# A change to a kernel

A Trainium2 kernel in Tile. Each change is traced through the code before it is run; then its result is given, and at the end why.

## The inputs

From the reference program:

~~~python
D_MODEL = 1024
BATCH = 1
SEQ = 512
DEPTH = 2
SSM_GROUP = 16
N_GROUPS = D_MODEL // SSM_GROUP
SSM_STATE = 64
N_HEADS = 16
HEAD_DIM = D_MODEL // N_HEADS
ATTN_DIM = N_HEADS * HEAD_DIM
D_FF = 4 * D_MODEL
Q_BLOCK = 128
N_A_LAYERS = DEPTH // 2
N_B_LAYERS = DEPTH - N_A_LAYERS
RMS_EPS = 1e-6
DT_MIN = 1e-3
DT_MAX = 1e-1
DEPTH_2 = 1
MEM_LEN = 256
DIFF_HEADS = 8
DIFF_HEAD_DIM = 64
DIFF_V_DIM = 2 * DIFF_HEAD_DIM
DIFF_QK_WIDTH = DIFF_HEADS * 2 * DIFF_HEAD_DIM
DIFF_WIDTH = DIFF_HEADS * DIFF_V_DIM
CONV_WIDTH = D_MODEL
CONV_K = 3
MEM_HEADS = 4
MEM_HEAD_DIM = 256
MEM_WIDTH = MEM_HEADS * MEM_HEAD_DIM
N_BRANCH = 3
D_FF_2 = 4 * D_MODEL
NORM_EPS = 1e-6
MASK_VALUE = -1e30
SPLIT_SIZES = (DIFF_QK_WIDTH, DIFF_QK_WIDTH, DIFF_WIDTH, 3 * CONV_WIDTH, MEM_WIDTH, N_BRANCH * D_MODEL)
SPLIT_POINTS = tuple(int(v) for v in np.cumsum(SPLIT_SIZES)[:-1])
PROJ_WIDTH = int(sum(SPLIT_SIZES))
_drawn_inputs = setup_inputs
def setup_inputs(seed=0):
    out = dict(first_inputs(seed))
    for name, value in second_inputs(seed + 1).items():
        if name != "x":
            out[name + "_2"] = value
    return out
def setup_inputs(seed=0):
    import zlib
    import numpy as np
    out = dict(_drawn_inputs(seed))
    spreads = {}
    factors = {'ssm_a_re': 64.0,
     'norm_mem_g_2': 8.0,
     'q_norm_g_2': 6.577,
     'k_norm_g_2': 6.163,
     'lam_k1_2': 2.997,
     'lam_q2_2': 24.141,
     'lam_k2_2': 64.0,
     'subln_g_2': 11.855,
     'mq_norm_g_2': 8.0,
     'mk_norm_g_2': 8.0,
     'norm_mlp_g_2': 3.802}
    for name, (base, spread) in spreads.items():
        noise = np.random.default_rng([zlib.crc32(name.encode()), seed]).standard_normal(out[name].shape)
        drawn = base * np.exp(spread * noise) if base else spread * noise
        out[name] = __import__('jax').numpy.asarray(drawn.astype(out[name].dtype))
    for name, factor in factors.items():
        out[name] = (out[name] * factor).astype(out[name].dtype)
    return out
~~~

## The kernel

This version passes the check below. Parts that the changes do not touch are left out, as marked.

~~~python
import math
from contextlib import ExitStack
import numpy as np
import concourse.bass as bass
import concourse.tile as tile
from concourse import mybir
F32 = mybir.dt.float32
F32R = mybir.dt.float32r
I32 = mybir.dt.int32
AF = mybir.ActivationFunctionType
ALU = mybir.AluOpType
AX = mybir.AxisListType
P = 128
S = 512
# ... lines 15 to 18 left out
MAGIC = 12582912.0
LAM_INIT = 0.8 - 0.6 * math.exp(-0.3 * 0)
AHEAD = 2
UBUFS = 10
SQ = (0, 1, 2, 3)
WH = (3, 5, 7)
WO = (4, 6, 8)
NT = (1, 2, 3, 5, 7)
# ... lines 27 to 32 stand in the diff
WB = 16
ME = ("PE", "Activation")
TB = 75 - WB
WE = {"1": 1, "2": 0, "3": 1, "4": 1, "a11": 0, "s1": 0, "a12": 0, "s2": 0, "a22": 0, "s4": 0, "s3": 0}
PAIRED = (0, 4, 1, 5, 2, 6, 3, 7)
EM = 0
VX = (0, 0)
DF = (1,)
WL = (1, 1)
FILL = (9, 0, 2, 0, 1, 1, 0, 0, 2, 3, 0, 1, 1, 0, 1, 1, 0, 0, 0, 0, 2, 0, 1, 1, 0, 0, 0, 0, 0, 1, 0, 0, 2, 0, 1, 1, 0, 0, 1, 0, 0, 0, 0, 0, 6, 0, 2, 2, 0, 2, 6, 5, 1, 3)
MULT, ADD, SUB, MAX, MIN = ALU.mult, ALU.add, ALU.subtract, ALU.max, ALU.min
C_MSK, C_SH, C_SF, C_LT, C_HM, C_END = 0, 128, 176, 224, 230, 246
GAINS = ("mlp0", "mlp1", "kv", "mix1", "fin", "mix2", "mlp2", "mem")
G_OFF = {n: 8 * i for i, n in enumerate(GAINS)}
O_QN, O_KN, O_SUB, O_MQ, O_MK, O_BG, O_CW, O_BF, O_END = 64, 65, 66, 67, 69, 71, 95, 119, 120
# ... lines 48 to 72 left out
def layout(**a):
# ... lines 74 to 80 left out
    o["xT"] = c(x.T.reshape(8, P, S).transpose(1, 0, 2))
    o["xU"] = c(x.reshape(64, 8, 64, 16)[:, ::-1].transpose(1, 3, 2, 0).reshape(P, 64, 64))
    o["memT"] = c(f("mem_2")[0].T.reshape(8, P, M).transpose(1, 0, 2))
    def pair(v):
        return v.reshape((32, 2, 64) + v.shape[2:]).transpose(
            (1, 2, 0) + tuple(range(3, 1 + v.ndim))).reshape((P, 32) + v.shape[2:])
    pa = np.empty((P, 3, 32), np.float32)
    pa[:, 0] = pair(np.broadcast_to(f("ssm_log_dt")[0][:, None], (64, 64)))
    pa[:, 1] = pair(f("ssm_a_re")[0])
    pa[:, 2] = pair(f("ssm_a_im")[0])
    o["spA"] = pa
    o["spB"] = np.stack([pair(f("ssm_b_re")[0]), pair(f("ssm_b_im")[0])], axis=1)
    o["spC"] = np.stack([pair(f("ssm_c_re")[0].transpose(0, 2, 1)),
                         pair(f("ssm_c_im")[0].transpose(0, 2, 1))], axis=1)
# ... lines 95 to 101 left out
    pc = np.zeros((P, O_END), np.float32)
    for n, v in zip(GAINS, (f("mlp_norm")[0], f("mlp_norm")[1], f("kv_norm"), f("mix_norm")[1], f("final_norm"),
                            f("norm_mix_g_2")[0], f("norm_mlp_g_2")[0], f("norm_mem_g_2")[0])):
        pc[:, G_OFF[n]:G_OFF[n] + 8] = col(v)
    pc[:, O_QN] = np.tile(f("q_norm_g_2")[0], 2)
    pc[:, O_KN] = np.tile(f("k_norm_g_2")[0], 2)
    pc[:, O_SUB] = f("subln_g_2")[0]
    pc[:, O_MQ:O_MQ + 2] = col(f("mq_norm_g_2")[0])
    pc[:, O_MK:O_MK + 2] = col(f("mk_norm_g_2")[0])
    pc[:, O_BG:O_BG + 24] = col(f("b_gate_2")[0])
    for i in range(3):
        pc[:, O_CW + 8 * i:O_CW + 8 * i + 8] = col(f("conv_w_2")[0][i])
    pc[:, O_BF] = np.tile(f("b_f"), 8)
    o["pcol"] = pc
# ... lines 116 to 120 left out
    def mov(w):
        return c(w.reshape(4, 2, P, 2, S).transpose(3, 0, 2, 1, 4))
    wg = f("ssm_w_glu")[0].reshape(4, 8, 2, 16, 2 * D).transpose(0, 2, 1, 3, 4).reshape(D, 2 * D)
    o["glu"] = stat(wg)
    for l in range(2):
        o[f"w1_{l}"] = stat(f("mlp_w1")[l])
        o[f"w2_{l}"] = stat(f("mlp_w2")[l])
# ... lines 128 to 141 left out
    o["wao"] = stat(f("w_attn_o_2")[0])
    o["wco"] = stat(f("w_conv_o_2")[0])
    o["wmo"] = stat(f("w_mem_o_2")[0])
    o["woo"] = stat(f("w_o_2")[0])
    return o
class Ctx:
# ... lines 148 to 151 left out
        self.wp = self.pool(self.es, "wp", 2)
        self.sm = self.pool(self.es, "sm", 2)
        self.zp = self.pool(self.es, "zp", 16)
# ... lines 155 to 159 left out
    def pool(self, es, n, b, **k):
        return es.enter_context(self.tc.tile_pool(name=n, bufs=b, **k))
# ... lines 162 to 164 left out
    def nm(self, s):
        self.n += 1
        return f"{s}_{self.n}"
    def t(self, s="t", dt=F32):
        return self.tp.tile([P, S], dt, tag="t", name=self.nm(s), bufs=TB - UBUFS)
    def u(self, s="u", dt=F32):
        return self.tp.tile([P, S], dt, tag="u", name=self.nm(s), bufs=UBUFS)
    def x(self, s, dt=F32R):
        return self.zp.tile([P, S], dt, tag="z", name=self.nm(s))
    def ps(self, s="ps"):
        return self.pa.tile([P, S], F32, tag="at", name=self.nm(s))
    def psum(self, bufs, banks=0):
        self.pe_.close()
        self.pa = self.pool(self.pe_, "pa", bufs, space=bass.MemoryType.PSUM, reuse_waits="tile")
        if banks:
            t = [self.pa.tile([P, S], F32, tag=f"bank{i}", name=self.nm("bank"), bufs=1) for i in range(5)]
            self.bank = [(t[2 * i], t[2 * i + 1], t[4][:, 256 * i:256 * i + 256]) for i in range(2)]
    def acc(self, s="acc"):
        return self.pm.tile([P, S], F32, tag="acc", name=self.nm(s))
    def macc(self, s="macc"):
        return self.pq.tile([P, S], F32, tag="mem", name=self.nm(s))
    def load_consts(self):
# ... lines 187 to 193 left out
        self.pc = self.cp.tile([P, O_END], F32, name="pcol")
        self.cr = self.cp.tile([P, 256 + C_LT - C_SH], F32R, name="cstr")
        self.ident_r, self.mask_r, self.sel = self.cr[:, 0:128], self.cr[:, 128:256], self.cr[:, 256:]
    def load_more(self):
        nc = self.nc
        nc.sync.dma_start(self.cst, self.a["cst"])
        nc.scalar.copy(self.ident_r, self.ident)
        nc.scalar.copy(self.mask_r, self.cst[:, C_MSK:C_MSK + 128])
        nc.scalar.copy(self.sel, self.cst[:, C_SH:C_LT])
    def gain(self, n):
        return self.pc[:, G_OFF[n]:G_OFF[n] + 8]
# ... lines 205 to 225 left out
        k, r, acc, xc, sc = mk("ek"), mk("er"), mk("ea"), mk("ex"), mk("es", I32)
# ... lines 227 to 235 left out
        v.scalar_tensor_tensor(out, acc, 1.0, sc.bitcast(F32), ADD, MULT)
    def hilo(self, src, hi, lo):
        self.nc.scalar.copy(hi, src)
        self.nc.vector.tensor_tensor(lo, src, hi.bitcast(F32), SUB)
    def raw(self, ap):
        w = self.wp.tile([P, 8, 128], F32, tag="wraw", name=self.nm("wraw"), bufs=4)
        self.nc.sync.dma_start(w.rearrange("p a b -> p (a b)"), ap.rearrange("p a b -> p (a b)"))
# ... lines 243 to 252 stand in the diff
        o.append(("wf", (0, 0), "kv"))
        v("wv", 1, "kv")
        for m in range(8):
            o.append(("wk", (m, 0), "kv"))
            o.append(("wq", (m, 0), "mix1"))
        o.extend(("wo", (m, 0), None) for m in range(8))
        mlp(1)
        v("wvd", 0, None)
        v("wvd", 1, None)
        win = lambda m: o.append(("win", (m, 0), None))
        proj = [2 * b + i % 2 + 8 * (i // 2) for b in range(4) for i in range(4)] + [56 + m for m in range(8)]
        for n in range(24):
            win(proj[n])
# ... lines 266 to 285 stand in the diff
                for b, y in ((1, 4), (2, 5)):
                    if i >= b and o[i - b][2] == PAIR and (b == 1 or o[i - 1][2] != PAIR):
                        d = y
                self.steps.append((t - d, i, lambda i=i, name=name, idx=idx, x=x: self.parts(i, name, idx, x)))
                t += 4
        self.steps.sort(key=lambda x: x[0])
        self.steps.reverse()
    def parts(self, i, name, idx, gain):
        ap = self.a[name][idx]
        w = self.raw(ap)
        if gain is not None:
            sh = list(ap.shape)
            o = sh[1] * idx[1]
# ... lines 299 to 303 left out
    def narrow(self, w, e):
        hi, lo = (self.hp.tile([P, S], F32R, tag="w", name=self.nm(n), bufs=WB) for n in ("whi", "wlo"))
        x, y = (t.rearrange("p (a b) -> p a b", b=128) for t in (hi, lo))
        self.nc.scalar.copy(x, w)
        e.tensor_tensor(y, w, x.bitcast(F32), SUB)
        return hi, lo
    def combine(self, i, name, idx):
        v, g_ = self.nc.vector, self.nc.gpsimd
        r, q = {}, {}
# ... lines 313 to 321 stand in the diff
                self.nc.scalar.copy(hi, q[key])
                W[n].tensor_tensor(lo, q[key], hi.bitcast(F32), SUB)
            return do
        def sub(n, out, x, y, op=SUB):
            def do():
                if out not in q:
                    q[out] = self.u("ws")
                W[n].tensor_tensor(q[out], q[x], q[y], op)
            return do
        W = {n: (v, g_)[x] for n, x in WE.items()}
        return (load, sub("1", "t", (2, 1), (2, 2), ADD), parts("a11", (1, 1)), parts("s1", "t"), parts("a12", (1, 2)),
                sub("2", "t", "t", (1, 1)), parts("s2", "t"), sub("4", (1, 2), (1, 2), "t"), parts("a22", (2, 2)),
                sub("3", (2, 1), (2, 1), (1, 1)), parts("s4", (1, 2)), parts("s3", (2, 1)))
    def supply(self, t):
        self.now = max(self.now, t)
        while self.steps and self.steps[-1][0] <= self.now:
            self.steps.pop()[2]()
    def weights(self, key):
        assert self.order[self.used] == key, (self.order[self.used], key)
        self.supply(self.at[self.used])
        self.used += 1
        return self.ready.pop(self.used - 1) if key[2] != PAIR else self.ready[self.used - 1]
    def later(self, n, fn):
        self.due.append([n, fn])
    def tick(self):
        now = []
        for d in self.due:
            d[0] -= 1
            if d[0] <= 0:
                now.append(d)
        self.due = [d for d in self.due if d[0] > 0]
        for d in now:
            d[1]()
    def flush(self):
        while self.due:
            self.tick()
    def group(self, name, idx, xs, fold=None, p=None):
        p, run = self.begin(name, idx, xs, fold, p)
        run(0, 8 * len(idx))
        return p
    def begin(self, name, idx, xs, fold=None, p=None):
        pe = self.nc.tensor
        self.tick()
        p = self.acc() if p is None else p
        last = 8 * len(idx) - 1
        w = {}
        def run(k0, k1):
            for i in range(k0, k1):
                if i // 8 not in w:
                    w[i // 8] = self.weights((name, idx[i // 8], fold))
                hi, lo = w[i // 8]
                k = i % 8
                if k and k % 2 == 0:
                    self.supply(self.now + 1)
                xh, xl = xs[0][i], xs[1][i]
                c = slice(128 * (k % 4), 128 * (k % 4) + 128)
                wh, wl = hi[k // 4][:, c], lo[k // 4][:, c]
                pe.matmul(p, wh, xh, start=i == 0, stop=False)
                pe.matmul(p, wh, xl, start=False, stop=False)
                pe.matmul(p, wl, xh, start=False, stop=i == last)
        return p, run
    def tokens(self, name, xs, half, fold=None, each=None):
        pe = self.nc.tensor
        acc = [self.ps("acv") for _ in range(4)]
        for kp in range(4):
            self.tick()
            hi, lo = self.weights((name, (half, kp), fold))
            for kk in range(2):
                k = 2 * kp + kk
                wh, wl = hi[kk], lo[kk]
                for t in range(4):
                    tk = slice(128 * t, 128 * t + 128)
                    xh, xl = xs[0][k][:, tk], xs[1][k][:, tk]
                    pe.matmul(acc[t], xh, wh, start=k == 0, stop=False)
                    pe.matmul(acc[t], xh, wl, start=False, stop=False)
                    pe.matmul(acc[t], xl, wh, start=False, stop=k == 7)
# ... lines 398 to 403 stand in the diff
        acc = [self.u("ssum") for _ in sums]
        sq = [self.u("sq") for _ in range(4)] if sums else None
        for m in range(8):
            a, b = self.x("xh"), self.x("xl")
            if g is None:
                self.hilo(h[m], a, b)
            else:
                s_.activation(a, h[m], AF.Copy, scale=g[:, m:m + 1])
                v.scalar_tensor_tensor(b, h[m], g[:, m:m + 1], a.bitcast(F32), MULT, SUB)
            hi.append(a)
            lo.append(b)
            for i, (f, e) in enumerate(sums):
                q = sq[(len(sums) * m + i) % 4] if m else acc[i]
                s_.activation(q, h[m], AF.Square, scale=1.0 if f is None else f[:, m:m + 1])
                if m:
                    e.tensor_tensor(acc[i], acc[i], q, ADD)
        return (hi, lo), acc
    def halves(self, x, e):
        hi, lo = self.t("sh", F32R), self.t("sl", F32R)
        self.nc.scalar.copy(hi, x)
        e.tensor_tensor(lo, x, hi.bitcast(F32), SUB)
        return hi, lo
    def colsum(self, acc):
        p = self.ps("csum")
        for t in range(4):
            for i, x in enumerate(acc):
# ... lines 430 to 432 left out
    def allsum(self, acc):
        p = self.ps("rbp")
        for i, x in enumerate(acc):
# ... lines 436 to 449 left out
    def bcast(self, dg, name="rb"):
        p = self.allsum(dg)
        rb = self.t(name)
        self.nc.scalar.copy(rb, p)
# ... lines 454 to 459 left out
    def glu(self, x, zs):
        v, s_ = self.nc.vector, self.nc.scalar
        for m in range(8):
            early = self.ps if m < 2 else self.acc
            pg = self.group("glu", [(8 + m, 0)], zs, p=early())
            th = self.t("th")
            s_.activation(th, pg, AF.Tanh, scale=0.5)
            pv = self.group("glu", [(m, 0)], zs, p=early())
            v.scalar_tensor_tensor(th, th, 1.0, pv, ADD, MULT)
            v.scalar_tensor_tensor(x[m], th, 0.5, x[m], MULT, ADD)
        return x
    def mlp(self, h, n, out=None):
        v, s_, g_, pe = self.nc.vector, self.nc.scalar, self.nc.gpsimd, self.nc.tensor
        xs, (sq,) = self.split(h, self.gain(f"mlp{n}"), ((None, EM and g_ or v),))
        R, F, B, wait = {}, {}, {}, []
        L, H = slice(0, 256), slice(256, 512)
        def n0():
            R["q"] = self.halves(sq, g_)
        def n1():
            R["d"] = self.diag(self.rcol(self.colsum(R["q"])))
        def n2():
            R["b"] = self.bcast(R["d"])
            while wait:
                hidden(*wait.pop(0))
        for i, f in zip(NM, (n0, n1, n2)):
            self.later(i, f)
        def cut(src, n, k, o):
            if (n, k) not in B:
                B[n, k] = self.t(n, F32R), self.t(n, F32R)
            a, b = (x[:, 256 * o:256 * o + 256] for x in B[n, k])
            s_.copy(a, src)
            v.tensor_tensor(b, src, a.bitcast(F32), SUB)
            return a, b
        def hidden(src, k, half):
            e = self.t("e")
            v.scalar_tensor_tensor(e, src, 0.0, R["b"], MAX, MULT)
            s_.activation(e, e, AF.Square)
            if not half:
                t = self.u("t1")
                F[k] = e, t
                B[11, k] = cut(e[:, L], "b1t", k, 0)
                v.tensor_tensor(t[:, L], e[:, H], e[:, L], SUB)
                B["t1", k] = cut(t[:, L], "b1t", k, 1)
                return
            e1, t = F.pop(k)
            x, y = self.t("b2", F32R), self.t("b2", F32R)
            self.hilo(e, x, y)
            B[21, k], B[22, k] = (x[:, L], y[:, L]), (x[:, H], y[:, H])
            z = self.u("t2")
            v.tensor_tensor(z[:, L], e[:, H], t[:, L], SUB)
            v.tensor_tensor(z[:, H], e[:, L], z[:, L], SUB)
            x, y = self.t("t24", F32R), self.t("t24", F32R)
            self.hilo(z, x, y)
# ... lines 513 to 538 stand in the diff
                for m in PAIRED:
                    p = self.group(f"w1_{n}", [(8 * c + m, 0)], xs)
                    if "b" in R:
                        hidden(p, m % 4, m // 4)
                    else:
                        u = self.t("u")
# ... lines 545 to 551 stand in the diff
    def scores(self, pairs, s):
        pe = self.nc.tensor
        X, Y, Z = self.bank[s]
        out = [Y[:, 0:128], Z, Y[:, 128:512], X]
        for qb in (1, 3, 0, 2):
            L = 128 * (qb + 1)
            for i, (l, r) in enumerate(pairs):
                pe.matmul(out[qb], l[:, 128 * qb:128 * qb + 128], r[:, 0:L], start=i == 0, stop=False,
                          skip_group_check=True)
            pe.matmul(out[qb][:, L - 128:L], self.ident_r, self.mask_r, start=False, stop=True,
                      skip_group_check=True)
        return out
    def softmax(self, sc, scale=None):
        v, s_ = self.nc.vector, self.nc.scalar
        X, Y, Z = (self.t(n) for n in ("px", "py", "pz"))
        o = [Y[:, 0:128], Z[:, 0:256], Y[:, 128:512], X]
        nm, su, rs = self.small("nm"), self.small("su"), self.small("rs")
        nm2 = nm if scale is None else self.small("nm2")
        for qs in ((1,), (3, 0, 2)) if scale is not None else ((1,), (3,), (0,), (2,)):
            for qb in qs:
                v.tensor_reduce(nm[:, qb:qb + 1], sc[qb], AX.X, MAX, negate=True)
            if scale is not None:
                c = slice(1, 2) if len(qs) == 1 else slice(0, 4)
                v.tensor_tensor(nm2[:, c], nm[:, c], scale[:, c], MULT)
            for qb in qs:
                c = slice(qb, qb + 1)
                s_.activation(o[qb], sc[qb], AF.Exp, bias=nm2[:, c], scale=1.0 if scale is None else scale[:, c],
# ... lines 579 to 581 left out
    def transposed(self, pr, s, z=None):
        pe = self.nc.tensor
        X, Y, Z = self.bank[s]
        Z = Z if z is None else z
        o = [X, Y[:, 0:384], Z, Y[:, 384:512]]
# ... lines 587 to 591 left out
        for p, w in ((X, 512), (Y, 512), (Z, 256)):
            a, b = (self.t(n, F32R)[:, :w] for n in ("ph", "pl"))
            self.hilo(p, a, b)
            hl.append((a, b))
        return [hl[0], tuple(x[:, 0:384] for x in hl[1]), hl[2], tuple(x[:, 384:512] for x in hl[1])]
    def pv(self, o, pt, vh, vl):
        pe = self.nc.tensor
        for kb in range(4):
            ah, al = pt[kb]
            d = o[:, 128 * kb:512]
            pe.matmul(d, vh[kb], ah, start=kb == 0, stop=False, skip_group_check=True)
            pe.matmul(d, vh[kb], al, start=False, stop=False, skip_group_check=True)
            pe.matmul(d, vl[kb], ah, start=False, stop=kb == 3, skip_group_check=True)
    def normed(self, h, rb, g=None):
        v, xs = self.nc.vector, ([], [])
        def each(kp):
            for m in (2 * kp, 2 * kp + 1):
# ... lines 609 to 613 left out
                make = self.x if kp < 3 else lambda s: self.t(s, F32R)
                x, y = make("nh"), make("nl")
                self.hilo(n, x, y)
                xs[0].append(x)
                xs[1].append(y)
        return xs, each
    def token_parts(self, acc, rc):
        v, s_ = self.nc.vector, self.nc.scalar
        vh, vl = [], []
        for t in range(4):
            a, b = self.t("vh", F32R), self.t("vl", F32R)
            s_.activation(a, acc[t], AF.Copy, scale=rc[:, t:t + 1])
# ... lines 626 to 629 left out
    def head_parts(self, acc, rc):
        v, s_ = self.nc.vector, self.nc.scalar
        out = []
        for t in range(4):
            out.append([])
            for i in range(2):
                w = self.t("vhl", F32R)
                hi, lo = (w.rearrange("p (h x d) -> p h x d", x=2, d=64)[:, :, x] for x in range(2))
                src = acc[t][:, 256 * i:256 * i + 256].rearrange("p (h d) -> p h d", d=64)
                s_.activation(hi, src, AF.Copy, scale=rc[:, t:t + 1])
                v.scalar_tensor_tensor(lo, src, rc[:, t:t + 1], hi.bitcast(F32), MULT, SUB)
                out[t].append(w)
        return out
    def pv2(self, o, pt, vs):
        pe = self.nc.tensor
        for kb in range(4):
            ah, al = pt[kb]
            c = slice(128 * kb, 512)
            pe.matmul(o[:, c], vs[kb], ah, start=kb == 0, stop=False, skip_group_check=True)
            pe.matmul(o[0:64, c], vs[kb][:, 0:64], al, start=False, stop=kb == 3, skip_group_check=True)
    def fox(self, h):
        nc, v, s_, g_, pe = self.nc, self.nc.vector, self.nc.scalar, self.nc.gpsimd, self.nc.tensor
        a = self.a
        xs, (sq,) = self.split(h, None, ((None, v),))
# ... lines 654 to 668 left out
        acc = self.tokens("wv", xs, 0, "kv")
# ... lines 670 to 678 left out
        s_.activation(f1, f1, AF.Exp, scale=-1.0)
        s_.activation(f1, f1, AF.Ln, bias=self.ones[:, 0:1])
# ... lines 681 to 685 left out
        L, R = self.t("L"), self.t("R")
# ... lines 687 to 729 left out
        oh, ol, part = [], [], []
# ... lines 731 to 746 left out
        fill = lambda: next(more, None)
# ... lines 748 to 757 left out
        with self.tc.manual_schedule(engines={mybir.EngineType.PE}):
            sf = head(0)
            for n in range(16):
# ... lines 761 to 772 left out
                pv, lo = self.ps("pv"), self.t("olo")
# ... lines 774 to 796 left out
    def square_parts(self, z, fast=False):
        g_ = self.nc.gpsimd
        q, hi, lo = self.t("sq"), self.t("qh", F32R), self.t("ql", F32R)
# ... lines 800 to 806 left out
    def rms(self, qs, half, width, put, back=True, when=WH):
# ... lines 808 to 810 left out
        R = {}
# ... lines 812 to 848 left out
    def ssm(self, es):
        nc, tc, a = self.nc, self.tc, self.a
        v, g_, s_, pe = nc.vector, nc.gpsimd, nc.scalar, nc.tensor
# ... lines 852 to 854 left out
        s2 = self.pool(es, "s2", 2)
# ... lines 856 to 870 left out
        def fill():
            for _ in range(next(fills)):
                next(mem, None)
# ... lines 874 to 893 left out
        ldt, are, aim = pa[:, 0], pa[:, 1], pa[:, 2]
        T = sp.tile([P, 8, 256], F32, name="tt")
        hr, hi = (sp.tile([P, 8, 128], F32, name=f"hb{j}") for j in range(2))
# ... lines 897 to 930 left out
        for _ in range(2):
# ... lines 932 to 968 left out
        nr, den, t1, t2 = small("nr", 32), small("den", 32), small("t1", 32), small("t2", 32)
        be = sp.tile([P, 2, 32], F32, name="be")
# ... lines 971 to 983 left out
        for w in (1, 2, 4):
            br, bi = lr[:, w:w + 1].to_broadcast([P, w, 32]), li[:, w:w + 1].to_broadcast([P, w, 32])
# ... lines 986 to 1009 left out
        tl, th = (er[:, 0], tlm, ep[:, 0]), (er[:, 1], ei[:, 1], ep[:, 1])
        zh, zl = [], []
        st = [{} for _ in range(4)]
        def tw(n, b=1):
            return s2.tile([P, 8, 64], F32, name=self.nm(n), tag=n, bufs=b)
# ... lines 1015 to 1031 left out
        def scale(Q):
# ... lines 1033 to 1143 left out
        def gelu(Q):
            y = st[Q]["y"]
            zt = [s2.tile([P, S], F32, name=self.nm("zt"), tag="zt") for _ in range(2)]
            for hf in range(2):
# ... lines 1148 to 1150 left out
                for g2 in range(2):
                    src = p.rearrange("p (j g c) -> p j g c", g=2, c=64)[:, :, g2]
# ... lines 1153 to 1161 left out
        with tc.manual_schedule(engines={mybir.EngineType.DVE, mybir.EngineType.Pool}):
            inputs(0)
            outputs(0)
            c3, s3 = (t.rearrange("p (l g) -> p l g", g=32)[:, 1:3].unsqueeze(3) for t in (cs, sn))
# ... lines 1166 to 1216 left out
    def mem_kv(self):
        nc, v, s_, g_, pe, a = self.nc, self.nc.vector, self.nc.scalar, self.nc.gpsimd, self.nc.tensor, self.a
        self.mkd = self.dp.tile([4, P, S], F32, name="mkd")
        self.mvd = self.dp.tile([4, P, S], F32, name="mvd")
        mt, first = [], None
        for i in range(4):
# ... lines 1223 to 1225 left out
            first = first or self.raw(a["wmk"][0, 0])
# ... lines 1227 to 1251 left out
        for h in range(4):
            z = tmp("mz")
            for j in range(2):
                w = first or self.raw(a["wmk"][2 * h + j, 0])
                first = None
# ... lines 1257 to 1279 left out
        hi, lo = [], []
# ... lines 1281 to 1295 left out
                wl = self.wp.tile([P, 8, 128], F32R, tag="wraw", name=self.nm("wmvl"), bufs=4).rearrange("p a b -> p (a b)")
# ... lines 1297 to 1312 left out
    def second(self, h):
        nc, v, s_, g_, pe, a = self.nc, self.nc.vector, self.nc.scalar, self.nc.gpsimd, self.nc.tensor, self.a
        pc, cst = self.pc, self.cst
# ... lines 1316 to 1319 left out
        xs, (sq1, sq2) = self.split(h, gg, ((None, v), (gf, g_)))
# ... lines 1321 to 1329 left out
        sc_ = self.cp.tile([P, 4 + 24], F32, name="scaled")
# ... lines 1331 to 1367 left out
        acc = self.tokens("wvd", xs, 0)
        vh, vl = self.token_parts(acc, rc)
        xn, each = self.normed(h, lambda: N["b"], gg)
        acc = self.tokens("wvd", xs, 1, None, each)
# ... lines 1372 to 1374 left out
        xs = xn
# ... lines 1376 to 1380 left out
        def steps(run):
# ... lines 1382 to 1419 left out
        ths = {}
        def gate(br, m):
            p, run = self.begin("win", [(56 + 8 * br + m, 0)], xs)
            yield from steps(run)
            th = self.t("th")
            s_.activation(th, p, AF.Tanh, scale=0.5, bias=sc_[:, 4 + 8 * br + m:5 + 8 * br + m])
            ths[br, m] = th
            yield
        zm, zq, mq = [], [], []
        def mqueries(m):
            p, run = self.begin("win", [(48 + m, 0)], xs)
            yield from steps(run)
            z, q = self.t("zm"), self.t("zmq")
            s_.copy(z, p)
# ... lines 1434 to 1437 left out
            if m % 2:
                g_.tensor_tensor(q, q, zq[m - 1], ADD)
                x, y = self.t("qh", F32R), self.t("ql", F32R)
                s_.copy(x, q)
                g_.tensor_tensor(y, q, x.bitcast(F32), SUB)
                mq.append((x, y))
        def fillers():
            for n in range(9, 16):
                yield from project(n)
            for m in range(8):
                yield from gate(0, m)
# ... lines 1449 to 1451 left out
        def fill(n):
            for _ in range(n):
                next(more, None)
# ... lines 1455 to 1459 left out
        oraw, osq, oh, ol = [], [], [], []
        self.rest = WL[1] and g_ or v
        with self.tc.manual_schedule(engines={mybir.EngineType.PE}):
            for n in range(9):
                list(project(n))
# ... lines 1465 to 1468 left out
            fill(4)
            two = softmaxed(0, 1, scored(0, 1))
            for hd in range(8):
                fill(4)
                if hd < 7:
                    sc = scored(hd + 1, 0)
                (o0, r0), (o1, r1_) = one, two
# ... lines 1476 to 1479 left out
                fill(DF[0])
                pt = self.transposed(o0, 1, self.ps("pz")[:, 0:256])
                if hd < 7:
                    one = softmaxed(hd + 1, 0, sc)
                fill(3 - DF[0])
                if hd < 6:
                    prepare(hd + 2)
                fill(1)
                cs = slice(128 * (hd % 4), 128 * (hd % 4) + 128)
                o = self.ps("pv")
                self.pv(o, pt, [t[:, cs] for t in vh], [t[:, cs] for t in vl])
                r = self.t("oraw")
                s_.copy(r, o)
                oraw.append(r)
                if hd < 7:
                    sc = scored(hd + 1, 1)
                    two = softmaxed(hd + 1, 1, sc)
# ... lines 1497 to 1500 left out
                if hd == 3:
                    vh, vl = ([self.t(n, F32R) for _ in range(4)] for n in ("vh", "vl"))
                    for i, t in enumerate(vh + vl):
# ... lines 1504 to 1510 left out
        g_.memset(mkr, 0.0)
        y, q = (self.sm.tile([P, 2, 4], F32, name=self.nm(n), tag=n) for n in ("mny", "mnq"))
        self.newton(mkr[:, :, 0:4], mks, y, q)
        while len(zm) < 8:
            fill(1)
            if len(zm) in (3, 6) and len(oh) < 4 * (len(zm) // 3):
                for hd in range(len(oh), len(oh) + 4):
                    p = self.rbc(N["o", hd // 4], hd % 4, True)
                    v.scalar_tensor_tensor(oraw[hd], oraw[hd], sc_[:, 1:2], p, MULT, MULT)
                    x, y = self.t("oh", F32R), self.t("ol", F32R)
                    self.hilo(oraw[hd], x, y)
                    oh.append(x)
                    ol.append(y)
# ... lines 1524 to 1542 stand in the diff
            nc.sync.dma_start(t, self.mvd[i])
            x, y = self.t("vmh", F32R), self.t("vml", F32R)
            self.hilo(t, x, y)
            vmh.append(x)
            vml.append(y)
        mqk = {}
        def mprepare(hd):
            kr = self.t("mkr")
            nc.sync.dma_start(kr, self.mkd[hd])
            p = self.rbc(N["mk"], hd, True, M)
            for j in range(2):
                z = kr[:, M * j:M * j + M]
                v.scalar_tensor_tensor(z, z, pc[:, O_MK + j:O_MK + j + 1], p, MULT, MULT)
            kh, kl = self.t("mkh", F32R), self.t("mkl", F32R)
            self.hilo(kr, kh, kl)
            q = []
            for j in range(2):
                x, y = self.t("mqh", F32R), self.t("mql", F32R)
                g = sc_[:, 2 + j:3 + j]
                s_.activation(x, zm[2 * hd + j], AF.Copy, scale=g)
# ... lines 1563 to 1597 stand in the diff
            pts = []
            for i in range(2):
                p = self.ps("msc")
                for u in range(2):
                    qb = 2 * i + u
                    o = p[:, M * u:M * u + M]
                    n = 0
                    for j in range(2):
                        tq = slice(128 * qb, 128 * qb + 128)
                        jk = slice(M * j, M * j + M)
                        for l, r in ((q[j][0], kh), (q[j][0], kl), (q[j][1], kh)):
                            pe.matmul(o, l[:, tq], r[:, jk], start=n == 0, stop=n == 5, skip_group_check=True)
                            n += 1
                v.tensor_reduce(nm[:, 2 * i:2 * i + 2], p.rearrange("p (u m) -> p u m", m=M), AX.X, MAX, negate=True)
                rq = N["mq"][:, :, hd]
                v.tensor_tensor(nm[:, 2 * i:2 * i + 2], nm[:, 2 * i:2 * i + 2], rq[:, 2 * i:2 * i + 2], MULT)
                e = self.t("mp")
                for u in range(2):
                    qb = 2 * i + u
                    s_.activation(e[:, M * u:M * u + M], p[:, M * u:M * u + M], AF.Exp, bias=nm[:, qb:qb + 1],
                                  scale=rq[:, qb:qb + 1], accum_out=su[:, qb:qb + 1])
                pts.append(e)
            v.reciprocal(rs, su)
# ... lines 1621 to 1627 stand in the diff
                for qb in range(4):
                    o = M * (qb % 2) + 128 * mb
                    pe.transpose(p[:, 128 * qb:128 * qb + 128], pts[qb // 2][:, o:o + 128], self.ident)
                x, y = self.t("mph", F32R), self.t("mpl", F32R)
                self.hilo(p, x, y)
# ... lines 1633 to 1639 stand in the diff
                n = 0
                for mb in range(2):
                    i = 2 * mb + hd // 2
# ... lines 1643 to 1664 stand in the diff
def program(nc, tc, a):
    K = Ctx(nc, tc, a)
    K.load_consts()
    K.plan()
    K.dp = K.es.enter_context(tc.tile_pool(name="dp", bufs=1, space=bass.MemoryType.DRAM))
    with ExitStack() as es:
        K.x2d = K.dp.tile([8, P, S], F32, name="x2d")
        with tc.manual_schedule(engines={mybir.EngineType.PE}):
            zs = K.ssm(es)
    with ExitStack() as es:
        K.hp = K.pool(es, "hp", WB, reuse_waits="tile")
        K.ones_r = K.pool(es, "op", 1, reuse_waits="tile").tile([P, 128], F32R, name="ones_r")
        nc.scalar.copy(K.ones_r, K.ones)
# ... lines 1678 to 1691 left out
def kernel(**inputs):
# ... lines 1693 to 1699 left out
    a["y"] = nc.dram_tensor("y", (P, 8, S), F32, kind="ExternalOutput").ap()
# ... lines 1701 to 1704 left out
    return np.ascontiguousarray(y.transpose(2, 1, 0).reshape(1, S, D))
~~~

## The check

Each version is built for the chip and then run in the instruction-level simulator with its race detector on. The run must end, and the outputs must be finite and agree with the reference within bounds. A version can fail by a data race, a semaphore race, a deadlock, NaN or inf, wrong values, a read of memory that it has not written, or a refusal by the build. The simulator fills memory that was never written with NaN and refuses most reads of bytes that still belong to an earlier tile. Tile gives a tile its slot at its first write; tiles of one tag take their slots in the order in which the code first writes them, while other ready work may be reordered; a deadlock over slots is found when the kernel is built.

## Change 1, to the kernel above

~~~diff
--- before.py
+++ after.py
@@ -27,6 +27,7 @@
 NF = (1, 2, 5)
 NM = (1, 2, 3)
 PAIR = "pair"
+SW = ("woo",)
 N0 = (-16, -11, -10, -9, -8, -7, -6, -6, -4, -4, -3, -1)
 N1 = (-10, -7, -6, -5, -4, -4, -3, -3, -2, -2, -1, 0)
 LEAD = (N0, N1)
@@ -243,10 +244,11 @@
         return w
     def plan(self):
         o = [("glu", (m + d, 0), None) for m in range(8) for d in (8, 0)]
+        two = lambda n, m0, c=0: o.extend((n, ((m, c), (m + 1, c)), PAIR) for m in range(m0, m0 + 8, 2))
         def mlp(n):
             for c in range(4):
                 o.extend((f"w1_{n}", (8 * c + m, 0), None) for m in PAIRED)
-                o.extend((f"w2_{n}", (m, c), PAIR) for m in range(0, 8, 2))
+                two(f"w2_{n}", 0, c)
         mlp(0)
         v = lambda n, half, g: o.extend((n, (half, kp), g) for kp in range(4))
         v("wv", 0, "kv")
@@ -266,20 +268,23 @@
         for m in range(48, 56):
             win(m)
         o.extend(("wao", (m, 0), None) for m in range(8))
-        for n in range(24):
-            win((24, 40, 32)[n % 3] + n // 3)
-        for br, w in ((2, "wmo"), (1, "wco")):
-            for m in range(8):
-                win(56 + 8 * br + m)
-                o.append((w, (m, 0), None))
-        o.extend(("woo", (m, 0), None) for m in range(8))
+        for n in range(12):
+            m = (24, 40, 32)[n % 3] + n // 3 * 2
+            o.append(("win", ((m, 0), (m + 1, 0)), PAIR))
+        for br in (2, 1):
+            two("win", 56 + 8 * br)
+        for w in ("wmo", "wco", "woo"):
+            if w in SW:
+                two(w, 0)
+            else:
+                o.extend((w, (m, 0), None) for m in range(8))
         mlp(2)
         self.order, self.used, self.now, self.ready, self.steps, self.at = o, 0, 0, {}, [], []
         t = 0
         for i, (name, idx, x) in enumerate(o):
             self.at.append(t)
             if x == PAIR:
-                self.steps.extend((t + d, i, f) for d, f in zip(LEAD[0 if idx[0] == 0 else 1], self.combine(i, name, idx)))
+                self.steps.extend((t + d, i, f) for d, f in zip(LEAD[o[i - 1][2] == PAIR], self.combine(i, name, idx)))
                 t += 7
             else:
                 d = 4 * AHEAD
@@ -313,9 +318,14 @@
         self.ready[i] = r
         def load():
             for o in range(2):
-                for k in range(2):
-                    t = q[o + 1, k + 1] = self.t("pw")
-                    self.nc.sync.dma_start(t, self.a[name][idx[0] + o, idx[1]][:, 4 * k:4 * k + 4].rearrange("p a b -> p (a b)"))
+                ap = self.a[name][idx[o]]
+                if name[:2] == "w2":
+                    for k in range(2):
+                        q[o + 1, k + 1] = self.t("pw")
+                        self.nc.sync.dma_start(q[o + 1, k + 1], ap[:, 4 * k:4 * k + 4].rearrange("p a b -> p (a b)"))
+                else:
+                    w = self.raw(ap).rearrange("p a b -> p (a b)")
+                    q[o + 1, 1], q[o + 1, 2] = w[:, 0:S], w[:, S:2 * S]
         def parts(n, key):
             def do():
                 hi, lo = r[n] = [self.hp.tile([P, S], F32R, tag="w", name=self.nm(n), bufs=WB) for n in ("whi", "wlo")]
@@ -398,6 +408,55 @@
             if each is not None:
                 each(kp)
         return acc
+    def pair(self, name, idx, B, h1, h2, add):
+        self.tick()
+        w = self.weights((name, idx, PAIR))
+        L, H = slice(0, 256), slice(256, 512)
+        X, Y, Z, V = self.ps("sx")[:, L], self.ps("sy")[:, L], self.ps("sz")[:, L], self.acc("sv")[:, L]
+        o = {11: h1[:, L], 12: h1[:, H], 21: h2[:, L], 22: h2[:, H]}
+        seen = set()
+        for p, a, b, start, into in ((X, "a11", 11, True, (11,)), (Y, "s1", "t1", True, (22,)),
+                                     (Z, "a12", 21, True, (11,)), (X, "s2", "t2", False, (12,)),
+                                     (V, "a22", "t4", True, (21,)), (Y, "s4", 22, False, (12,)),
+                                     (X, "s3", "t3", False, (21, 22))):
+            hi, lo = w[a]
+            for k in range(4):
+                xh, xl = B[b, k]
+                c = slice(128 * k, 128 * k + 128)
+                for i, (l, r) in enumerate(((hi, xh), (hi, xl), (lo, xh))):
+                    self.nc.tensor.matmul(p, l[:, c], r, start=start and k == i == 0, stop=k == 3 and i == 2,
+                                          skip_group_check=True)
+            for q in into:
+                add(o[q], p, q not in seen)
+                seen.add(q)
+            if a != "s3":
+                self.supply(self.now + 1)
+    def fresh(self, o, p, first):
+        if first:
+            self.nc.scalar.copy(o, p)
+        else:
+            self.nc.vector.tensor_tensor(o, p, o, ADD)
+    def pair_new(self, name, idx, B, n="pn"):
+        o = self.t(n), self.t(n)
+        self.pair(name, idx, B, *o, self.fresh)
+        return o
+    def quarters(self, B, k, e1, e2, make, e=None):
+        v = e or self.nc.vector
+        L, H = slice(0, 256), slice(256, 512)
+        t, z = self.u("tq"), self.u("tq")
+        v.tensor_tensor(t[:, L], e1[:, H], e1[:, L], SUB)
+        v.tensor_tensor(t[:, H], e1[:, H], e2[:, H], SUB)
+        v.tensor_tensor(z[:, L], e2[:, H], t[:, L], SUB)
+        v.tensor_tensor(z[:, H], e2[:, L], z[:, L], SUB)
+        for src, l, r in ((t, "t1", "t3"), (e2, 21, 22), (z, "t2", "t4")):
+            x, y = make("qx"), make("qy")
+            self.hilo(src, x, y)
+            B[l, k], B[r, k] = (x[:, L], y[:, L]), (x[:, H], y[:, H])
+        if k % 2 == 0:
+            B["x", k] = make("qx"), make("qy")
+        x, y = (w[:, 256 * (k % 2):256 * (k % 2) + 256] for w in B["x", k - k % 2])
+        self.hilo(e1[:, L], x, y)
+        B[11, k] = x, y
     def split(self, h, g=None, sums=()):
         v, s_ = self.nc.vector, self.nc.scalar
         hi, lo = [], []
@@ -513,26 +572,7 @@
             B["t2", k], B["t4", k] = (x[:, L], y[:, L]), (x[:, H], y[:, H])
             v.tensor_tensor(t[:, H], e1[:, H], e[:, H], SUB)
             B["t3", k] = cut(t[:, H], "t3t", k // 2, k % 2)
-        def pair(key, h1, h2):
-            self.tick()
-            w = self.weights(key)
-            X, Y, Z, V = self.ps("sx")[:, L], self.ps("sy")[:, L], self.ps("sz")[:, L], self.acc("sv")[:, L]
-            o = {11: h1[:, L], 12: h1[:, H], 21: h2[:, L], 22: h2[:, H]}
-            for p, a, b, start, into in ((X, "a11", 11, True, (11,)), (Y, "s1", "t1", True, (22,)),
-                                         (Z, "a12", 21, True, (11,)), (X, "s2", "t2", False, (12,)),
-                                         (V, "a22", "t4", True, (21,)), (Y, "s4", 22, False, (12,)),
-                                         (X, "s3", "t3", False, (21, 22))):
-                hi, lo = w[a]
-                for k in range(4):
-                    xh, xl = B[b, k]
-                    c = slice(128 * k, 128 * k + 128)
-                    for i, (l, r) in enumerate(((hi, xh), (hi, xl), (lo, xh))):
-                        pe.matmul(p, l[:, c], r, start=start and k == i == 0, stop=k == 3 and i == 2,
-                                  skip_group_check=True)
-                for q in into:
-                    v.tensor_tensor(o[q], p, o[q], ADD)
-                if a != "s3":
-                    self.supply(self.now + 1)
+        add = lambda o, p, first: v.tensor_tensor(o, p, o, ADD)
         with self.tc.manual_schedule(engines={getattr(mybir.EngineType, e) for e in ME}):
             for c in range(4):
                 B.clear()
@@ -545,7 +585,7 @@
                         s_.copy(u, p)
                         wait.append((u, m % 4, m // 4))
                 for m in range(0, 8, 2):
-                    pair((f"w2_{n}", (m, c), PAIR), h[m], h[m + 1])
+                    self.pair(f"w2_{n}", ((m, c), (m + 1, c)), B, h[m], h[m + 1], add)
                     if c == 3 and out is not None:
                         self.nc.sync.dma_start(out[:, m], h[m])
                         self.nc.sync.dma_start(out[:, m + 1], h[m + 1])
@@ -1524,19 +1564,36 @@
         fill(1)
         self.rms(mq, False, 256, lambda c, r: N.update(mq=c), False)
         self.later(3, lambda: N.update(mk=self.rows_back(mkr, 2)))
-        mrg = []
-        def merge(w, ins, br):
-            for m in range(8):
-                if (br, m) not in ths:
-                    list(gate(br, m))
-                th = ths.pop((br, m))
-                p = self.group(w, [(m, 0)], ins)
-                v.scalar_tensor_tensor(th, th, 1.0, p, ADD, MULT)
-                if br == 0:
-                    mrg.append(th)
-                else:
-                    v.tensor_tensor(mrg[m], mrg[m], th, ADD)
-        merge("wao", (oh, ol), 0)
+        X = {}
+        L, H = slice(0, 256), slice(256, 512)
+        for k in range(4):
+            e = [self.u("xe") for _ in range(2)]
+            for i in range(2):
+                g_.tensor_tensor(e[i], xs[0][k + 4 * i].bitcast(F32), xs[1][k + 4 * i].bitcast(F32), ADD)
+            X[11, k] = xs[0][k][:, L], xs[1][k][:, L]
+            X[21, k], X[22, k] = ((xs[0][k + 4][:, c], xs[1][k + 4][:, c]) for c in (L, H))
+            t, z = self.u("tq"), self.u("tq")
+            v.tensor_tensor(t[:, L], e[0][:, H], e[0][:, L], SUB)
+            v.tensor_tensor(t[:, H], e[0][:, H], e[1][:, H], SUB)
+            v.tensor_tensor(z[:, L], e[1][:, H], t[:, L], SUB)
+            v.tensor_tensor(z[:, H], e[1][:, L], z[:, L], SUB)
+            x, y = xs[0][k][:, H], xs[1][k][:, H]
+            self.hilo(t[:, L], x, y)
+            X["t1", k] = x, y
+            if k % 2 == 0:
+                X["x", k] = self.x("t3h"), self.x("t3l")
+            x, y = (w[:, 256 * (k % 2):256 * (k % 2) + 256] for w in X["x", k - k % 2])
+            self.hilo(t[:, H], x, y)
+            X["t3", k] = x, y
+            x, y = self.t("t24", F32R), self.t("t24", F32R)
+            self.hilo(z, x, y)
+            X["t2", k], X["t4", k] = (x[:, L], y[:, L]), (x[:, H], y[:, H])
+        mrd = self.dp.tile([8, P, S], F32, name="mrd")
+        for m in range(8):
+            th = ths.pop((0, m))
+            p = self.group("wao", [(m, 0)], (oh, ol))
+            v.scalar_tensor_tensor(th, th, 1.0, p, ADD, MULT)
+            nc.sync.dma_start(mrd[m], th)
         vmh, vml = [], []
         for i in range(4):
             t = self.t("vmr")
@@ -1563,35 +1620,33 @@
                 v.scalar_tensor_tensor(y, zm[2 * hd + j], g, x.bitcast(F32), MULT, SUB)
                 q.append((x, y))
             mqk[hd] = (kh, kl, q)
-        ch, cl, cv = [], [], {}
+        ys, cv = [], {}
         def conv(n):
-            m, i = n // 3, n % 3
-            cw = lambda k: pc[:, O_CW + 8 * k + m:O_CW + 8 * k + m + 1]
-            p = self.group("win", [((24, 40, 32)[i] + m, 0)], xs)
-            if i == 0:
-                cv[m] = self.t("cx")
-                s_.copy(cv[m], p)
-            elif i == 1:
-                c, y = cv[m], self.t("cx")
-                v.tensor_tensor(c, c, p, MULT)
-                v.tensor_scalar(y, c, cw(2), None, MULT)
-                v.scalar_tensor_tensor(y[:, 1:], c[:, :S - 1], cw(1), y[:, 1:], MULT, ADD)
-                v.scalar_tensor_tensor(y[:, 2:], c[:, :S - 2], cw(0), y[:, 2:], MULT, ADD)
-                cv[m] = y
-            else:
-                y = cv[m]
-                v.tensor_tensor(y, y, p, MULT)
-                x, l = self.t("ch", F32R), self.t("cl", F32R)
-                self.hilo(y, x, l)
-                ch.append(x)
-                cl.append(l)
-        jobs = [lambda n=n: conv(n) for n in range(24)]
+            m, i = n // 3 * 2, n % 3
+            cw = lambda k, m: pc[:, O_CW + 8 * k + m:O_CW + 8 * k + m + 1]
+            c0 = (24, 40, 32)[i] + m
+            p = self.pair_new("win", ((c0, 0), (c0 + 1, 0)), X, "cx")
+            for j in range(2):
+                if i == 0:
+                    cv[m + j] = p[j]
+                elif i == 1:
+                    c, y = cv[m + j], p[j]
+                    v.tensor_tensor(c, c, y, MULT)
+                    v.tensor_scalar(y, c, cw(2, m + j), None, MULT)
+                    v.scalar_tensor_tensor(y[:, 1:], c[:, :S - 1], cw(1, m + j), y[:, 1:], MULT, ADD)
+                    v.scalar_tensor_tensor(y[:, 2:], c[:, :S - 2], cw(0, m + j), y[:, 2:], MULT, ADD)
+                    cv[m + j] = y
+                else:
+                    y = cv[m + j]
+                    v.tensor_tensor(y, y, p[j], MULT)
+                    ys.append(y)
+        jobs = [lambda n=n: conv(n) for n in range(12)]
         def fill(n):
             for _ in range(n):
                 jobs.pop(0)()
         mprepare(0)
-        fill(2)
-        omh, oml = [], []
+        fill(1)
+        om = []
         for hd in range(4):
             kh, kl, q = mqk.pop(hd)
             nm, su, rs = self.small("nm"), self.small("su"), self.small("rs")
@@ -1621,7 +1676,7 @@
             for qb in range(4):
                 o = pts[qb // 2][:, M * (qb % 2):M * (qb % 2) + M]
                 v.tensor_scalar(o, o, rs[:, qb:qb + 1], None, MULT)
-            fill(2)
+            fill(1)
             pt = []
             for mb in range(2):
                 p = self.ps("mpt")
@@ -1633,7 +1688,7 @@
                 pt.append((x, y))
             if hd < 3:
                 mprepare(hd + 1)
-            fill(2)
+            fill(1)
             for dt in range(2):
                 p = self.ps("mo")
                 cs = slice(M * (hd % 2) + 128 * dt, M * (hd % 2) + 128 * dt + 128)
@@ -1643,22 +1698,63 @@
                     for l, r in ((vmh[i], pt[mb][0]), (vmh[i], pt[mb][1]), (vml[i], pt[mb][0])):
                         pe.matmul(p, l[:, cs], r, start=n == 0, stop=n == 5)
                         n += 1
-                x, y = self.t("omh", F32R), self.t("oml", F32R)
-                self.hilo(p, x, y)
-                omh.append(x)
-                oml.append(y)
+                x = self.t("om")
+                s_.copy(x, p)
+                om.append(x)
         fill(len(jobs))
-        merge("wmo", (omh, oml), 2)
-        merge("wco", (ch, cl), 1)
+        for br in (2, 1):
+            for m in range(0, 8, 2):
+                c0 = 56 + 8 * br + m
+                p = self.pair_new("win", ((c0, 0), (c0 + 1, 0)), X, "th")
+                for j in range(2):
+                    s_.activation(p[j], p[j], AF.Tanh, scale=0.5, bias=sc_[:, 4 + 8 * br + m + j:5 + 8 * br + m + j])
+                    ths[br, m + j] = p[j]
+        def merges(w, src, make, br):
+            if w in SW:
+                B = {}
+                for k in range(4):
+                    self.quarters(B, k, src[k], src[k + 4], make if k < 2 else lambda n: self.t(n, F32R))
+                for m in range(0, 8, 2):
+                    p = self.pair_new(w, ((m, 0), (m + 1, 0)), B)
+                    for j in range(2):
+                        merged(m + j, br, p[j])
+            else:
+                ins = [], []
+                for x in src:
+                    a_, b_ = make("mh"), make("ml")
+                    self.hilo(x, a_, b_)
+                    ins[0].append(a_)
+                    ins[1].append(b_)
+                for m in range(8):
+                    merged(m, br, self.group(w, [(m, 0)], ins))
+        def merged(m, br, p):
+            th = ths.pop((br, m))
+            v.scalar_tensor_tensor(th, th, 1.0, p, ADD, MULT)
+            if br == 2:
+                x = self.t("mrg")
+                nc.sync.dma_start(x, mrd[m])
+                mrg.append(x)
+            v.tensor_tensor(mrg[m], mrg[m], th, ADD)
+        mrg = []
+        merges("wmo", om, self.x, 2)
+        merges("wco", ys, lambda n: self.t(n, F32R), 1)
         out = []
         for m in range(8):
             x = self.t("x2r")
             nc.sync.dma_start(x, self.x2d[m])
             out.append(x)
-        ms_, _ = self.split(mrg)
-        for m in range(8):
-            p = self.group("woo", [(m, 0)], ms_)
-            v.scalar_tensor_tensor(out[m], p, 0.5, out[m], MULT, ADD)
+        if "woo" in SW:
+            B = {}
+            for k in range(4):
+                self.quarters(B, k, mrg[k], mrg[k + 4], self.x if k < 2 else lambda n: self.t(n, F32R))
+            add = lambda o, p, first: v.scalar_tensor_tensor(o, p, 0.5, o, MULT, ADD)
+            for m in range(0, 8, 2):
+                self.pair("woo", ((m, 0), (m + 1, 0)), B, out[m], out[m + 1], add)
+        else:
+            ms_, _ = self.split(mrg)
+            for m in range(8):
+                p = self.group("woo", [(m, 0)], ms_)
+                v.scalar_tensor_tensor(out[m], p, 0.5, out[m], MULT, ADD)
         return out
 INS = ("cst", "idb", "bcs", "xT", "xU", "memT", "spA", "spB", "spC", "gd", "gB", "pcol", "lamv", "glu", "w1_0", "w2_0", "w1_1",
        "w2_1", "w1_2", "w2_2", "wk", "wv", "wf", "wq", "wo", "win", "wvd", "wmk", "wmv", "wao", "wco", "wmo", "woo")
~~~

### Trace

1. Hunks in order.
- `SW = ("woo",)`: only the output projection, besides `w2` and `win`, takes the seven-product form.
- `plan`: pair keys become `((m, c), (m + 1, c))`; conv and gates of branches 2 and 1 become pairs; then `wmo`, `wco` as singles and `woo` as pairs. The lead is chosen by whether the previous entry is a pair.
- `combine`: `load` uses tag "wraw" (4 slots) for all but `w2`.
- `pair`, `fresh`, `pair_new`, `quarters` become methods: PSUM `ps` x3, `acc` x1; tags "t", "u", "z".
- `mlp`: calls `self.pair` with an adding callback.
- `second`: builds `X` in place over `xs`; "wao" results go to DRAM `mrd`; conv is paired; `om` stays whole; gates, `merges` and `woo` follow.

2. Does the planned order match consumption? After "wao" the plan has 12 pairs, n=0: (24,25), n=1: (40,41), n=2: (32,33), n=3: (26,27), n=11: (38,39). `conv(n)` has `m, i = n // 3 * 2, n % 3` and `c0 = (24, 40, 32)[i] + m`: n=3 gives 26, n=11 gives 38. Calls: one `fill(1)`, two per head for 4 heads, so 9, then `fill(len(jobs))` takes 3: 12. Gates: br 2 gives 72..79, br 1 gives 64..71, the order of `two("win", 56 + 8 * br)`. Then wmo, wco, woo. `ths.pop((0, m))` needs gates of branch 0 to exist: `fillers` yields `gate(0, m)`, planned as 56+m ahead of 48..55, and the loop runs until `zm` holds 8. The assert in `weights` is met.

3. Wraw has 4 slots: can pairs hold more? Under N1 a pair loads at t-10 and last reads at t. The next loads at t-3, the one after at t+4. So two pairs, 4 tiles. Under N0 the load is at t-16, the end at t-1; the next pair loads at t-3, giving 4. Singles of `wco` take one tile and release it in the same step; the last is at t-4-8 = t-12, with 2 held, so 3. After `woo`, the first `w1_2` single has d=4, at t+3 relative to the last pair, which ended at t. Never a fifth. The views `w[:, 0:S]` and `w[:, S:2 * S]` are contraction chunks 0-3 and 4-7, as in the `w2` branch. Sub "4" writes in place, before "a22"/"s4" and after "a12" and "s2"; Tile orders that.

4. Is hp (16 slots) disturbed? A pair takes 14 slots. Patterns single-to-pair, pair-to-pair and pair-to-single keep the leads the MLP has: old rule N0 for the first pair (`idx[0] == 0`), N1 later; the new rule gives the same there and gives N0 at win, after wao, and at woo, after wco. The seven products are consumed in order a11, s1, a12, s2, a22, s4, s3, with `supply(now+1)` between. The staging is that of the MLP, only longer.

5. Algebra of `X`, in place. For k: e[0] = chunk k, e[1] = chunk k+4 in full (hi+lo on Pool, SBUF only, legal). t L = B12-B11, t H = B12-B22, z L = B22-tL, z H = B21-zL. These match t1, t3, t2, t4 of `hidden`. `self.hilo(t[:, L], x, y)` overwrites columns 256:512 of `xs[0][k]`, k 0..3: who still reads them? Pool's add (earlier in code, tracked) and matmuls of the earlier queries. Later users read only X[11,k] (columns L), 21 and 22 from k+4. Nothing uses full `xs` after. `quarters` matches likewise: (t: t1,t3), (e2: 21,22), (z: t2,t4), and 11 from e1 L. For k=1 the halves go to columns 256:512 of the tile made at k=0.

6. Does `fresh` read an unwritten block? `into` runs 11 (copy), 22 (copy), 11 (add), 12 (copy), 21 (copy), 12 (add), 21 and 22 (add). Each quadrant is copied before any add. X is read, then accumulated with start False: bits remain set by `start` and ACT or DVE reads do not alter them, as the Trainium skill's PSUM page states; X, Y, Z, V are separate tiles, so one group's first write cannot clear another's bits. Tile serializes each read against the next matmul in its bank.

7. Slots of "z" (16). `normed` holds 12 (kp<3), "t3h"/"t3l" add 4: 16. `wmo` then asks for 16, whose slots are freed by the last gate pair, earlier in code. `woo` asks 8 for k=0 and 6 for k=1: 14, after wmo. No cycle.

8. Slots of "t": 75-16-10 = 49. At `X`: xs chunks 6,7 4; oh/ol 16; ths 8; zm 8; mq possibly 8; that is 44, plus t24 8 makes 52. Does this lock? The last t24 tiles wait. "wao" group 0 needs only oh, ol, weights (hp, wraw) and ths, none behind t24. After it `th` goes to `mrd[m]` by DMA and its slot is freed; the mq readers come at early ticks and free 8 more. Blocked work holds only z tiles of "u" (about 2 of 10). So the wait drains.

9. Later t peaks. Head 2 after `mprepare(3)`: xs 4, t24 8, vmh/vml 8, mqk 6, pt 4, om 4 to 6, ys and cv 8: about 44. After gates: 4+8+om 8+ys 8+ths 16 = 44. In wco: ys 8, ths 8, mrg 8, ml 16 = 40. `woo`: mrg 8, out 8, 14 quarters = 30. Each is under 49. "u": 4 per k in X, with no supply inside that loop; in `quarters` 2 per k plus one "ws". Closes.

10. Ticks: `N["mq"]` needs up to 7 ticks, `N["mk"]` 3. "wao" makes 8 `begin` calls, so both are set before `mprepare(0)` and the first `rq`, although a pair ticks only once.

11. PSUM count: `pair` needs three live `ps` tiles plus one `acc`. The `psum(...)` call in force in the memory part lies in left-out lines; no printed line shows fewer than three there, so this remains a residual doubt.

12. Values: conv order copy, multiply, taps into `p[j]` (its old value is already consumed into c), multiply. `tensor_scalar` fills all columns before the shifted adds. Gate bias columns 4+8*br+m+j are right. `merged` loads `mrd[m]` written earlier, then adds branches 2 and 1. `woo` adds 0.5*p in each piece onto out: linear, so correct. Rounding is fp32 with hi/lo, as in the MLP.

13. The riskiest accesses are the in-place t1 over `xs` and the oversubscribed "t" tag at X. The first closes by `X[11, k]` taking only L, the second by `nc.sync.dma_start(mrd[m], th)` freeing slots. The forecast is a pass, with a hidden PSUM count or slot cycle as the main alternative.

Verdict before the run: it passes the check (chance of passing: 72 in 100).

### Result

The version passed the check.

## Why change 1 passed

A near version deadlocked:

~~~text
DeadlockException: Deadlock detected!
Tile qx_3984_19626 (needed by I-19628, InstTensorCopy from kernel.py::239) is waiting for a slot of tag 'z' of pool 'zp' (bufs=16); all of that tag's slots are held by qx_3964_19580, qx_3966_19584, qx_3968_19588, qx_3970_19592, qx_3974_19602, qx_3976_19606, qx_3978_19610, qx_3982_19622, qy_3965_19581, qy_3967_19585, qy_3969_19589, qy_3971_19593, qy_3975_19603, qy_3977_19607, qy_3979_19611, qy_3983_19623.
[cut]
~~~

From that version to this one:

~~~diff
--- before.py
+++ after.py
@@ -28,5 +28,5 @@
 NM = (1, 2, 3)
 PAIR = "pair"
-SW = ("wmo", "wco", "woo")
+SW = ("woo",)
 N0 = (-16, -11, -10, -9, -8, -7, -6, -6, -4, -4, -3, -1)
 N1 = (-10, -7, -6, -5, -4, -4, -3, -3, -2, -2, -1, 0)
@@ -1714,5 +1714,5 @@
                 B = {}
                 for k in range(4):
-                    self.quarters(B, k, src[k], src[k + 4], make)
+                    self.quarters(B, k, src[k], src[k + 4], make if k < 2 else lambda n: self.t(n, F32R))
                 for m in range(0, 8, 2):
                     p = self.pair_new(w, ((m, 0), (m + 1, 0)), B)
~~~

The easiest place to break was the projections' operand splitting, which draws on tag "z" with 16 slots. Besides two "tq" tiles of tag "u", one `quarters` call takes six tiles from `make`, and eight when `k % 2 == 0` because of `B["x", k]`. Four calls make 8+6+8+6 = 28. Every `pair` product runs `for k in range(4)` over `B[b, k]`, so the first slots come free only after all four calls.

The near version sent "wmo" through `self.quarters(B, k, src[k], src[k + 4], make)` with `make` as `self.x`. The message shows this: eight `qx` and eight `qy` hold the 16 slots, which is k=0 (8), k=1 (6) and the first two of k=2, and `qx_3984_19626`, the next tile, waits. The holders wait for matmuls that need the waiter.

In the passing version `SW = ("woo",)` sends "wmo" down the `else` branch: 8 × 2 = 16 tiles, an exact fit. "woo" keeps `self.x if k < 2 else lambda n: self.t(n, F32R)`: 14 in "z" and 14 in "t". The changed `quarters` line in `merges` never executes here; whether it alone would have sufficed is not run.

The message lists the holders; that each keeps its slot until its last reader is how Tile releases slots, which no printed line states.

On a chip. No chip run of this version is shown, and a pass in the simulator leaves that open.

The trace in hindsight. The forecast was right. Step 7 decided it: it counts 16 "z" tiles for wmo and 14 for woo, the count that the near version exceeded with 28. Step 13 then named other places as riskiest, though the near run broke on "z".

Step 9 is false in "ys and cv 8": in head 2 after `mprepare(3)` at most 7 conv calls have run, giving 4 in `ys` and 2 in `cv`, 6; its total stays under 49.

Step 11 rested on the left-out `psum(...)` call, and step 8's "about 2 of 10" is a guess; the pass settles that neither stops the build or the simulated run.

To carry over. When a product needs all contraction chunks' split operands before its first result, add up the tiles of every chunk in each tag they draw on and compare with that tag's slots, for each projection separately.
